# A change to a kernel

A Trainium2 kernel in raw Bass. Each change is traced through the code before it is run; then its result is given, and at the end why.

## The inputs

From the reference program:

~~~python
D_MODEL = 1024
BATCH = 1
SEQ = 1024
DEPTH = 1
HEAD_DIM = 64
BLOCK = 128
NEG_INF = -1e30
A_HEADS = 8
A_KV_HEADS = 2
A_WINDOW = 128
B_HEADS = 8
B_PATTERNS = ((128, 1), (512, 4), (2048, 16))
C_HEADS = 8
IDX_HEADS = 4
IDX_DIM = 64
TOPK_MAX = 256
D_HEADS = 8
N_BRANCH = 4
BRANCH_WIDTH = 8 * HEAD_DIM
N_ALIBI_HEADS = A_HEADS + B_HEADS + C_HEADS
D_FF = 2816
CONV_WIDTH = 3
LN_EPS = 1e-5
DEEPNORM_ALPHA = (2 * DEPTH) ** 0.25
DEEPNORM_BETA = (8 * DEPTH) ** -0.25
IN_SPLIT_SIZES = (
    A_HEADS * HEAD_DIM, A_KV_HEADS * HEAD_DIM, A_KV_HEADS * HEAD_DIM,
    B_HEADS * HEAD_DIM, B_HEADS * HEAD_DIM, B_HEADS * HEAD_DIM,
    C_HEADS * HEAD_DIM, HEAD_DIM, HEAD_DIM, IDX_HEADS * IDX_DIM, IDX_DIM, IDX_HEADS,
    D_HEADS * HEAD_DIM, D_HEADS * HEAD_DIM, D_HEADS * HEAD_DIM, D_HEADS,
)
IN_WIDTH = sum(IN_SPLIT_SIZES)
kernel_name = "hybrid_gated_parallel_mixer_deepnorm"
_drawn_inputs = setup_inputs
def setup_inputs(seed: int = 0) -> dict:
    key = jax.random.key(seed)
    ks = jax.random.split(key, 17)
    nrm = lambda k, shape, scale: jax.random.normal(k, shape, jnp.float32) * scale
    return {
        "x": nrm(ks[0], (BATCH, SEQ, D_MODEL), 1.0),
        "w_in": nrm(ks[1], (DEPTH, D_MODEL, IN_WIDTH), D_MODEL ** -0.5),
        "b_forget": jnp.linspace(1.0, 6.0, D_HEADS, dtype=jnp.float32)[None] + nrm(ks[2], (DEPTH, D_HEADS), 0.1),
        "sinks": nrm(ks[3], (DEPTH, A_HEADS), 0.5),
        "w_branch": nrm(ks[4], (DEPTH, N_BRANCH, BRANCH_WIDTH, D_MODEL), BRANCH_WIDTH ** -0.5),
        "w_gate": nrm(ks[5], (DEPTH, D_MODEL, N_BRANCH * D_MODEL), D_MODEL ** -0.5),
        "b_gate": nrm(ks[6], (DEPTH, N_BRANCH * D_MODEL), 0.1),
        "w_out": nrm(ks[7], (DEPTH, D_MODEL, D_MODEL), DEEPNORM_BETA * D_MODEL ** -0.5),
        "ln1_g": 1.0 + nrm(ks[8], (DEPTH, D_MODEL), 0.02),
        "ln1_b": nrm(ks[9], (DEPTH, D_MODEL), 0.02),
        "w_up": nrm(ks[10], (DEPTH, D_MODEL, D_FF), D_MODEL ** -0.5),
        "w_ffn_gate": nrm(ks[11], (DEPTH, D_MODEL, D_FF), D_MODEL ** -0.5),
        "conv_w": nrm(ks[12], (DEPTH, CONV_WIDTH, D_FF), CONV_WIDTH ** -0.5),
        "conv_b": nrm(ks[13], (DEPTH, D_FF), 0.02),
        "w_down": nrm(ks[14], (DEPTH, D_FF, D_MODEL), DEEPNORM_BETA * D_FF ** -0.5),
        "ln2_g": 1.0 + nrm(ks[15], (DEPTH, D_MODEL), 0.02),
        "ln2_b": nrm(ks[16], (DEPTH, D_MODEL), 0.02),
    }
def setup_inputs(seed=0):
    import zlib
    import numpy as np
    out = dict(_drawn_inputs(seed))
    spreads = {}
    factors = {'sinks': 6.62,
     'b_gate': 7.101,
     'ln1_g': 2.854,
     'ln1_b': 2.708,
     'conv_b': 8.0,
     'ln2_g': 2.863,
     'ln2_b': 2.858}
    for name, (base, spread) in spreads.items():
        noise = np.random.default_rng([zlib.crc32(name.encode()), seed]).standard_normal(out[name].shape)
        drawn = base * np.exp(spread * noise) if base else spread * noise
        out[name] = jnp.asarray(drawn.astype(out[name].dtype))
    for name, factor in factors.items():
        out[name] = (out[name] * factor).astype(out[name].dtype)
    return out
~~~

## The kernel

This version passes the check below. Parts that the changes do not touch are left out, as marked.

~~~python
import math
from contextlib import ExitStack
import numpy as np
import concourse.bass as bass
from concourse import mybir
F32 = mybir.dt.float32
F32R = mybir.dt.float32r
BF16 = mybir.dt.bfloat16
U32 = mybir.dt.uint32
U8 = mybir.dt.uint8
ALU = mybir.AluOpType
ACT = mybir.ActivationFunctionType
P = 128
D_MODEL = 1024
SEQ = 1024
NTOK = SEQ // P
NKT = D_MODEL // P
HALF = 512
HD = 64
# ... lines 20 to 23 left out
D_FF = 2816
NFF = D_FF // P
NCONV = 3
H_SLOTS = 8
LN_EPS = 1e-5
ALPHA = 2.0 ** 0.25
HUGE = 1e30
A, B, C, D = range(4)
# ... lines 32 to 44 left out
FIRST_TOPK = TOPK // P
SC_OFF = {}
# ... lines 47 to 51 left out
PT_SLOTS = 3
PROB_SLOTS = 3
# ... lines 54 to 66 left out
    def next(self, k=1):
        self.n += k
        return self.n
# ... lines 70 to 92 left out
BANK_OF = [sorted(set(_banks), key=_banks.index).index(g) for g in _banks]
# ... lines 94 to 145 left out
    at = {A: ((3, "q0", 0), (5, "q0", 1), (6, "q1", None)),
          C: ((8, "q0", 0), (14, "q0", 1), (16, "q1", None))}.get(
        br, ((3, "k0", 0), (6, "k0", 1), (10, "q0", 0), (14, "q", 1), (15, "q1", 0), (16, "k1", 0), (17, "k1", 1),
             (18, "v", 0), (21, "v", 1)))
# ... lines 150 to 174 left out
PRODUCTS = ([(0, 1), (1, 1), (0, 2), (1, 2)] + [(n, p) for n in range(2) for p in (6, 5, 7, 3, 4)]
            + [(n, p) for n in range(2, NFF) for p in (1, 6, 2, 5, 7, 3, 4)])
AT = {np_: q for q, np_ in enumerate(PRODUCTS)}
OP_SLOTS = 8
OP_EARLY = 4
OP_AHEAD = 6
# ... lines 181 to 190 stand in the diff
def pieces(n, size=HALF):
    return [(s, min(size, n - s)) for s in range(0, n, size)]
def build_layer(nc, x, w_in, b_forget, sinks, w_branch, w_gate, b_gate, w_out, ln1_g, ln1_b,
                w_up, w_ffn_gate, conv_w, conv_b, w_down, ln2_g, ln2_b, out):
    STEPS = steps()
    ctx = ExitStack()
    def sem(name):
        return ctx.enter_context(nc.semaphore(name))
    def sb(name, shape, dt=F32, scope=ctx):
        return scope.enter_context(nc.sbuf_tensor(name, shape, dt))
    with ctx:
        act_at = -(-nc.sbuf_base // 32) * 32
        act_hi = sb("act_hi", [P, NKT, SEQ], F32R)
        act_lo = sb("act_lo", [P, NKT, SEQ], F32R)
        w_raw = sb("w_raw", [P, 2, 1024])
        mid = sb("mid", [P, NKT, SEQ])
# ... lines 207 to 239 left out
        KB = 1024
        raw_at, wo_at = act_at + 64 * KB, mixer_at
        t23 = nc.alloc_sbuf_tensor_at("t23", [P, 4, 2, 2, HALF], F32R, offset=raw_at)
        gelu_s = nc.alloc_sbuf_tensor_at("gelu_s", [P, 2, SEQ], F32, offset=raw_at + 32 * KB)
        t4 = nc.alloc_sbuf_tensor_at("t4", [P, 2, 4, HALF], F32R, offset=raw_at + 40 * KB)
# ... lines 245 to 251 stand in the diff
        w_sum = nc.alloc_sbuf_tensor_at("w_sum", [P, 4, HALF], F32, offset=wo_at + 24 * KB)
        up_s = nc.alloc_sbuf_tensor_at("up_s", [P, SEQ], F32, offset=wo_at + 32 * KB)
# ... lines 254 to 269 stand in the diff
        chunk = [chunk2[:, 0:HALF], chunk2[:, HALF:1024]]
        obank = [obank2[:, 0:HALF], obank2[:, HALF:1024]]
        c_dram = nc.dram_tensor("c_forget", [HEADS, SEQ], F32, kind="Internal").ap()
# ... lines 273 to 278 stand in the diff
        late_params = sem("late_params")
# ... lines 280 to 289 left out
        turned_free = sem("turned_free")
# ... lines 291 to 294 left out
        t_lo = sem("t_lo")
# ... lines 296 to 299 left out
        op_lo = sem("op_lo")
        product_done = sem("product_done")
        first_taken = sem("first_taken")
        second_taken = sem("second_taken")
        combined = sem("combined")
        conv_set = sem("conv_set")
        conv_done = sem("conv_done")
        gelu_done = sem("gelu_done")
# ... lines 308 to 314 stand in the diff
        down_full = [sem(f"down_full{t}") for t in range(4)]
        down_free = [sem(f"down_free{t}") for t in range(4)]
# ... lines 317 to 340 left out
        split_done = sem("split_done")
# ... lines 342 to 345 left out
        ln_loaded = sem("ln_loaded")
        out_ready = sem("out_ready")
# ... lines 348 to 357 left out
        def stage(br):
            return mid[:, 3, :] if br in (B, D) else staged
        o_hi, o_lo = heads[:, 0:4, :], heads[:, 4:8, :]
# ... lines 361 to 367 stand in the diff
            if br == A:
# ... lines 369 to 384 left out
        def half_cols(h):
            return slice(h * HALF, (h + 1) * HALF)
# ... lines 387 to 395 left out
        def w_tile(src, c0, cols, kt=NKT):
# ... lines 397 to 464 left out
        def operand_source(n, p):
            if p in (1, 2):
                return up_raw[:, n % 2, (p - 1) * HALF:p * HALF]
            return gate_raw[:, n % 2, HALF:SEQ] if p == 4 else w_sum[:, SUM_OF[p], :]
        def product_place(n, p):
# ... lines 470 to 488 stand in the diff
            tiles, halves, splits, probs = (Tally(), Tally()), Tally(), Tally(), Tally()
# ... lines 490 to 694 left out
            for at, step in enumerate(STEPS):
# ... lines 696 to 819 left out
                elif kind == "up":
                    for q, (n, p) in enumerate(PRODUCTS):
# ... lines 822 to 845 left out
                        hi, lo = operand(q, 0), operand(q, 1)
                        for k in range(4):
                            cols = tokens_of(k)
                            for m, (w, part) in enumerate(((hi, 0), (hi, 1), (lo, 0))):
                                moving = tokens(p, part, k)
                                dst = place.rearrange("p (j t) -> p j t", t=P) if p in (6, 7) else place
                                last = nc.tensor.matmul(dst, w[:, cols], moving,
                                                        start=(p in (1, 6, 5) and k == 0 and m == 0),
                                                        stop=(k == 3 and m == 2),
# ... lines 855 to 889 stand in the diff
            ring = Tally()
            def load_weights(source):
                dram, kt, cols, _k = source
                g = ring.next() - 1
                if g >= 2:
                    sp.wait_ge(lo_ready, g - 1)
                at = 0
# ... lines 897 to 901 left out
            def load_up(n):
                sp.dma_start(up_raw[:, n % 2, :].rearrange("p (k c) -> p k c", c=P), w_tile(w_up[0], n * P, P)
                             ).then_inc(up_loaded[n % 2], 16)
            def load_gate(n):
# ... lines 906 to 915 stand in the diff
            def store_h(n):
# ... lines 917 to 928 stand in the diff
                sp.dma_start(mid[:, t, :], x[0, t * P:(t + 1) * P, :]).then_inc(x_loaded[t], 16)
            def forget_bias(h):
                if h == 0:
                    sp.wait_ge(c_stored, 16)
                sp.wait_ge(bias_used, h + 1)
                sp.dma_start((bias, dist)[h % 2][:, :], c_dram[h].partition_broadcast(P)
                             ).then_inc(c_bias[h % 2], 16)
            for step in STEPS[3:]:
# ... lines 937 to 957 left out
                if step[0] == "outproj":
                    for row, t in enumerate(ROWS):
                        sp.wait_ge(split_done, O_SPLITS + row + 1)
                        sp.dma_start(mid[:, row, :], x[0, t * P:(t + 1) * P, :]).then_inc(x_loaded[t], 16)
                    for n in range(2):
                        load_up(n)
                    for row, t in enumerate(ROWS):
                        if row == NTOK - 1:
                            sp.wait_ge(*outproj_done[0])
                            for n in range(2):
                                load_gate(n)
# ... lines 969 to 1005 stand in the diff
                sp.wait_ge(out_ready, NTOK + s)
                sp.dma_start(out[0, (NTOK - 1) * P:, half_cols(s)], mid[:, NTOK - 1, half_cols(s)]
                             ).then_inc(out_stored, 16)
            sp.wait_ge(out_stored, 16 * (NTOK + 1))
        @block.scalar
        def _(act):
# ... lines 1012 to 1041 left out
            def part(dst, src, func=ACT.Copy, **kw):
                nc.scalar.activation(dst, src, func, **kw).then_inc(act_part, 1)
# ... lines 1044 to 1057 left out
            def take_first(n):
                act.wait_ge(product_done, AT[n, 1] + 1)
                if n >= 2:
                    act.wait_ge(combined, 5 * (n - 2) + COMBINED[4])
                nc.scalar.activation(first_s[:, n % 2, :], product_place(n, 1), ACT.Copy).then_inc(first_taken, 1)
            def gelu(n):
                act.wait_ge(conv_done, n + 1)
                if n >= 2:
                    act.wait_ge(h_stored[n % 2], 16 * (n // 2))
                elif n == 0:
                    act.wait_ge(t_lo, 16)
                    act.wait_ge(x1_stored[NTOK - 2], 16)
# ... lines 1070 to 1089 stand in the diff
                last = nc.scalar.activation(prob_slot(br, u)[:, 0:n], prob_slot(br, u)[:, 0:n], ACT.Exp,
                                            bias=att_stat(0, u), scale=-1.0, accum_out=att_stat(1, u))
                if u % 2 == 1:
                    if br == A:
                        last = nc.scalar.activation(att_pair(2, u // 2), att_pair(0, u // 2), ACT.Exp,
                                                    bias=sink[:, h:h + 1])
                    last.then_inc(exp_done, 1)
# ... lines 1097 to 1179 left out
            for step in STEPS:
# ... lines 1181 to 1296 left out
                elif kind == "outproj":
# ... lines 1298 to 1303 left out
                    def x1_hi(row):
# ... lines 1305 to 1314 left out
                        else:
                            if j == 0:
                                act.wait_ge(lo_ready, len(ring_list))
                            else:
                                act.wait_ge(t_lo, 4 * j)
# ... lines 1320 to 1325 left out
                    for row in range(NTOK):
                        tiles[(row + 1) % 2].next()
                        if row >= 1:
# ... lines 1329 to 1335 stand in the diff
                    operands(AT[0, 5])
                    x1_hi(NTOK - 1)
                elif kind == "up":
                    for q in range(2, len(PRODUCTS)):
# ... lines 1340 to 1350 left out
                        elif p == 3:
# ... lines 1352 to 1354 left out
                            act.wait_ge(second_taken, n + 1)
                            act.wait_ge(combined, 5 * n + COMBINED[3])
                            if n >= 1:
                                act.wait_ge(h_ready, n)
                            nc.scalar.activation(conv_s[:, :], up_s[:, :], ACT.Identity, scale=convw[:, 2, n:n + 1],
# ... lines 1360 to 1388 stand in the diff
            def own(ins):
                ins.then_inc(pool_step, 1)
                pool.wait_ge(pool_step, own_steps.next())
            def split_weights(n=1):
                for _ in range(n):
# ... lines 1394 to 1396 left out
                    nc.gpsimd.tensor_tensor(split_into(1, g), w_raw[:, g % 2, 0:kt * cols],
                                            split_into(0, g).bitcast(F32),
                                            ALU.subtract).then_inc(lo_ready, 1)
            ops = Tally()
            def operands(last):
                while ops.n <= min(last, len(PRODUCTS) - 1):
                    q = ops.next() - 1
                    pool.wait_ge(op_hi, q + 1)
                    nc.gpsimd.tensor_tensor(operand(q, 1), operand_source(*PRODUCTS[q]), operand(q, 0).bitcast(F32),
                                            ALU.subtract).then_inc(op_lo, 1)
# ... lines 1407 to 1413 stand in the diff
                                        base=0, pattern=[[-1, P]], channel_multiplier=1))
# ... lines 1415 to 1436 left out
            for step in STEPS:
# ... lines 1438 to 1460 left out
                if step[0] == "outproj":
                    for j in range(4):
                        if j == 3:
                            operands(AT[0, 5])
                        for i, p in enumerate((6, 5, 7, 4)):
                            pool.wait_ge(t_hi, 4 * j + i + 1)
                            nc.gpsimd.tensor_tensor(token_block(p, 1, j), t_source(p, 2 * j + 1),
                                                    token_block(p, 0, j).bitcast(F32), ALU.subtract).then_inc(t_lo, 1)
                        if j >= 1:
                            operands(2 * j - 1)
# ... lines 1471 to 1480 stand in the diff
            chunks, obanks, parts, own_steps = Tally(), Tally(), Tally(), Tally()
            tiles, halves, pts, exps_done, keys = (Tally(), Tally()), Tally(), Tally(), Tally(), Tally()
            def own(ins):
                ins.then_inc(vec_step, 1)
                dve.wait_ge(vec_step, own_steps.next())
# ... lines 1486 to 1730 left out
            def v_lo():
                for c in range(2):
                    t = chunk_in().rearrange("p (t h c) -> p t h c", h=2, c=HD)
                    b = slice(4 * c, 4 * c + 4)
                    lo_part(v_view[:, b, :, HD:P], t, v_view[:, b, :, 0:HD]).then_inc(chunk_free, 1)
            def lo_part(dst, src, hi, waits=1):
# ... lines 1737 to 1770 stand in the diff
                    q = summed.next() - 1
                    n, p = PRODUCTS[q]
# ... lines 1773 to 1775 left out
                    a1, a2, b1, b2 = up[:, 0:HALF], up[:, HALF:SEQ], gate[:, 0:HALF], gate[:, HALF:SEQ]
                    s5, s6, s7, s3 = (w_sum[:, k, :] for k in range(4))
                    if n >= 1:
                        dve.wait_ge(op_lo, AT[n - 1, {6: 5}.get(p, p)] + 1)
# ... lines 1780 to 1806 left out
            for step in STEPS:
# ... lines 1808 to 1992 left out
                elif kind == "up":
# ... lines 1994 to 2002 left out
                    for q in range(4, len(PRODUCTS)):
# ... lines 2004 to 2027 left out
                        elif p == 4:
# ... lines 2029 to 2033 left out
                            for back in (1, 2):
                                ins = nc.vector.scalar_tensor_tensor(
                                    conv_s[:, back:SEQ], up_s[:, 0:SEQ - back],
                                    convw[:, NCONV - 1 - back, n:n + 1], conv_s[:, back:SEQ], ALU.mult, ALU.add)
                                if back == 1:
# ... lines 2039 to 2083 stand in the diff
    out = []
    pv, banks = 0, 2
# ... lines 2086 to 2111 left out
~~~

## The check

Each version is built for the chip and then run in the instruction-level simulator with its race detector on. The run must end, and the outputs must be finite and agree with the reference within bounds. A version can fail by a data race, a semaphore race, a deadlock, NaN or inf, wrong values, a read of memory that it has not written, or a refusal by the build. The simulator fills memory that was never written with NaN and refuses most reads of bytes that still belong to an earlier tile.

## Change 1, to the kernel above

~~~diff
--- before.py
+++ after.py
@@ -181,10 +181,20 @@
 SUM_OF = {5: 0, 6: 1, 7: 2, 3: 3}
 COMBINED = {6: 1, 5: 2, 7: 3, 3: 4, 4: 5}
 LAST = NFF - 1
-DN_SLOTS = 6
-DN_AHEAD = 4
-DN_TAIL = 5
-NORMED = [NFF + 5 + 4 * t for t in range(4)]
+KFF = NFF // 2
+DN_PRODUCTS = (6, 1, 7, 2, 4, 5, 3)
+DN_PLACE = {6: 0, 7: 0, 4: 0, 3: 0, 1: 1, 2: 1, 5: 1}
+NDOWN = KFF * len(DN_PRODUCTS)
+DN_ADDED = {6: ((1, 0),), 1: ((0, 1), (1, 0), (1, 1)), 7: ((1, 1),), 2: ((0, 0),), 4: ((0, 1),),
+            5: ((1, 1), (1, 0)), 3: ((1, 0),)}
+DN_FIRST = ((6, (1, 0)), (1, (0, 1)), (1, (1, 1)), (2, (0, 0)))
+NORMED = [5 * KFF + 2 + 3 * t for t in range(4)]
+DN_SUM = {5: 0, 6: 1, 7: 2, 3: 3, 4: 3}
+DN_SLOTS = 12
+DN_RAW = 4
+DN_AHEAD = 8
+DN_TAIL = 6
+ROWS_AT = [12, 14, 16, 18, 3, 5, 7, 9]
 T_MADE = {5: 1, 6: 2, 7: 3, 4: 4}
 ROWS = [t + 4 * u for t in range(4) for u in range(2)]
 OUT_ORDER = [(row, range(s, s + 4)) for s in (0, 4) for row in range(2)] + [(row, range(NKT)) for row in range(2, NTOK)]
@@ -245,7 +255,7 @@
         h_in = nc.alloc_sbuf_tensor_at("h_in", [P, 2, NKT, SEQ], F32, offset=act_at)
         op_early = nc.alloc_sbuf_tensor_at("op_early", [P, OP_EARLY, 2, HALF], F32R, offset=wo_at + 64 * KB)
         up_raw = nc.alloc_sbuf_tensor_at("up_raw", [P, 2, 1024], F32, offset=wo_at + 80 * KB)
-        dn_hi = nc.alloc_sbuf_tensor_at("dn_hi", [P, 2, 1024], F32R, offset=wo_at + 88 * KB)
+        dn_hi = nc.alloc_sbuf_tensor_at("dn_hi", [P, 4, HALF], F32R, offset=wo_at + 88 * KB)
         t_sum = nc.alloc_sbuf_tensor_at("t_sum", [P, 2, HALF], F32, offset=wo_at + 97 * KB)
         op_late = nc.alloc_sbuf_tensor_at("op_late", [P, OP_SLOTS - OP_EARLY, 2, HALF], F32R, offset=wo_at)
         gate_raw = nc.alloc_sbuf_tensor_at("gate_raw", [P, 2, 1024], F32, offset=wo_at + 16 * KB)
@@ -254,16 +264,17 @@
         gate_s = nc.alloc_sbuf_tensor_at("gate_s", [P, SEQ], F32, offset=wo_at + 36 * KB)
         conv_s = nc.alloc_sbuf_tensor_at("conv_s", [P, SEQ], F32, offset=wo_at + 40 * KB)
         first_s = nc.alloc_sbuf_tensor_at("first_s", [P, 2, HALF], F32, offset=wo_at + 44 * KB)
-        dn_raw = nc.alloc_sbuf_tensor_at("dn_raw", [P, 2, 1024], F32, offset=wo_at + 48 * KB)
-        dn_more = nc.alloc_sbuf_tensor_at("dn_more", [P, 2, 2, 1024], F32R, offset=wo_at + 64 * KB)
-        dn_last = nc.alloc_sbuf_tensor_at("dn_last", [P, 2, 2, 1024], F32R, offset=raw_at + 40 * KB)
-        dn_lo = nc.alloc_sbuf_tensor_at("dn_lo", [P, 2, 1024], F32R, offset=wo_at + 56 * KB)
+        row_stat = nc.alloc_sbuf_tensor_at("row_stat", [P, NTOK, 24], F32, offset=wo_at + 44 * KB)
+        dn_raw = nc.alloc_sbuf_tensor_at("dn_raw", [P, DN_RAW, HALF], F32, offset=wo_at + 48 * KB)
+        dn_more = nc.alloc_sbuf_tensor_at("dn_more", [P, 4, 2, HALF], F32R, offset=wo_at + 64 * KB)
+        dn_last = nc.alloc_sbuf_tensor_at("dn_last", [P, 4, 2, HALF], F32R, offset=raw_at + 40 * KB)
+        dn_lo = nc.alloc_sbuf_tensor_at("dn_lo", [P, 4, HALF], F32R, offset=wo_at + 56 * KB)
+        dn_sums = nc.alloc_sbuf_tensor_at("dn_sums", [P, 4, HALF], F32, offset=wo_at + 56 * KB)
         projection = ExitStack()
         wo_late = sb("wo_late", [P, 2, 4, D_MODEL], F32R, projection)
         wo_early = sb("wo_early", [P, 2, 4, D_MODEL], F32R, projection)
         projection.close()
         ln_gb = {1: (bias, dist), 2: (conv_s, up_s)}
-        h_hi, h_lo = act_hi[:, :, 0:HALF], act_lo[:, :, 0:HALF]
         pair = [ctx.enter_context(nc.psum_tensor(f"pair{k}", [P, 1024], F32)) for k in range(2)]
         chunk2 = ctx.enter_context(nc.psum_tensor("chunk2", [P, 1024], F32))
         obank2 = ctx.enter_context(nc.psum_tensor("obank2", [P, 1024], F32))
@@ -273,6 +284,7 @@
         merged_dram = nc.dram_tensor("merged_sum", [len(SPILLED), P, SEQ], F32, kind="Internal").ap()
         x1_dram = nc.dram_tensor("x1_rows", [SEQ, D_MODEL], F32, kind="Internal").ap()
         h_dram = nc.dram_tensor("hidden", [D_FF, SEQ], F32, kind="Internal").ap()
+        down_dram = nc.dram_tensor("down_sums", [NFF, P, 4 * HALF], F32, kind="Internal").ap()
         x_loaded = [sem(f"x_loaded{t}") for t in range(NTOK)]
         forget_set = sem("forget_set")
         params_loaded = sem("params_loaded")
@@ -308,7 +320,10 @@
         h_ready = sem("h_ready")
         h_stored = [sem(f"h_stored{k}") for k in range(2)]
         h_loaded = [sem(f"h_loaded{k}") for k in range(H_SLOTS)]
-        dn_loaded = [sem(f"dn_loaded{k}") for k in range(2)]
+        dn_loaded = [sem(f"dn_loaded{k}") for k in range(DN_RAW)]
+        sum_loaded = sem("sum_loaded")
+        down_summed = sem("down_summed")
+        sums_stored = sem("sums_stored")
         dn_hi_ready = sem("dn_hi_ready")
         dn_lo_ready = sem("dn_lo_ready")
         down_used = sem("down_used")
@@ -361,7 +376,9 @@
         ring_list = []
         split_order = []
         tile_released = []
-        def ln_stat(t):
+        def ln_stat(t, which):
+            if which == 2:
+                return row_stat[:, t, :]
             return stat[:, 16 + 24 * (t % 2):40 + 24 * (t % 2)]
         def prob_slot(br, u):
             k, w = u // 2 % PROB_SLOTS, u % 2
@@ -470,19 +487,35 @@
             w = n % 2
             return (pair[1][:, half_cols(w)], pair[0][:, half_cols(w)], obank[w])[PLACE[p]]
         outproj_done = []
+        SUM_STEPS = ({5: 2, 7: 2}, {2: 2, 5: 1, 7: 1}, {2: 2, 5: 2})
+        early_down = [(LAST, p) for p in (2, 5, 7, 3)]
         def x_bank(n):
             return (chunk, obank)[n // 2 % 2][n % 2]
         def h_slot(n):
-            return h_in[:, n // 4 % 2, n % 4, HALF:SEQ]
-        down_banks = (pair[1], chunk2, obank2, pair[0])
+            return h_in[:, n // 4 % 2, n % 4, 0:HALF]
+        def h_parts(n):
+            s = n % H_SLOTS
+            return [both[:, 4 + s, 0:HALF] if s < 4 else both[:, s - 4, HALF:SEQ] for both in (act_hi, act_lo)]
+        down_places = ((pair[1][:, half_cols(0)], pair[1][:, half_cols(1)], chunk[0], chunk[1]),
+                       (pair[0][:, half_cols(0)], pair[0][:, half_cols(1)], obank[0], obank[1]))
+        def down_reads(i, t):
+            return sum(len(DN_ADDED[p]) for p in DN_PRODUCTS[:i + 1])
         def down_released(n):
-            return (down_full[3], 2) if n == NFF - 1 else (down_used, n + (n < NFF))
+            i, k = n // KFF, n % KFF
+            return (down_full[3], i + 1) if k == KFF - 1 else (down_used, n - i + 1)
         def down_weights(n):
             s = n % DN_SLOTS
-            if s < 2:
+            if s < 4:
                 return dn_hi[:, s, :], dn_lo[:, s, :]
-            both = (dn_more, dn_last)[s // 2 - 1]
-            return both[:, s % 2, 0, :], both[:, s % 2, 1, :]
+            both = (dn_more, dn_last)[s // 4 - 1]
+            at = (s + 2 * (s < 8)) % 4
+            return both[:, at, 0, :], both[:, at, 1, :]
+        def summed_tile(n):
+            if n == LAST:
+                return [w_sum[:, 0:2, :], w_sum[:, 2:4, :]]
+            if n == LAST - 1:
+                return [tile[:, 0, :].rearrange("p (s x) -> p s x", s=2) for tile in (gate_raw, up_raw)]
+            return [dn_sums[:, 0:2, :], dn_sums[:, 2:4, :]]
         @block.tensor
         def _(pe):
             ring, chunks, obanks, pvs = Tally(), Tally(), Tally(), Tally()
@@ -855,35 +888,36 @@
                                                         skip_group_check=p in (2, 7, 4, 3))
                         last.then_inc(product_done, 1)
                 elif kind == "down":
-                    for half in range(2):
-                        together = NFF - DN_TAIL * half
-                        order = [(t, (k,), (0, HALF)) for k in range(together) for t in range(4)]
-                        order += [(t, range(together, NFF), (s,)) for t in range(4 * half) for s in (0, HALF)]
+                    for at_product, p in enumerate(DN_PRODUCTS):
+                        banks = down_places[DN_PLACE[p]]
+                        together = KFF - DN_TAIL if p == DN_PRODUCTS[-1] else KFF
+                        order = [(t, (k,)) for k in range(together) for t in range(4)]
+                        order += [(t, range(together, KFF)) for t in range(4) if together < KFF]
                         rows = {}
-                        for t, ks, ss in order:
-                            if ks[0] == 0 and half == 0:
-                                pe.wait_ge(*((second_taken, NFF), (turned_free, 4), (combined, 5 * LAST + COMBINED[3]),
-                                             (combined, 5 * NFF))[t])
+                        for t, ks in order:
+                            if ks[0] == 0 and at_product == 0:
+                                pe.wait_ge(*((second_taken, NFF) if t < 2 else (turned_free, 4)))
+                            elif ks[0] == 0 and at_product == 1:
+                                pe.wait_ge(combined, 5 * NFF)
                             elif ks[0] == 0:
-                                pe.wait_ge(down_free[t], 1)
+                                pe.wait_ge(down_free[t], down_reads(at_product - 2, t))
                             for k in ks:
-                                n = half * NFF + k
+                                n = at_product * KFF + k
                                 if k not in rows:
                                     pe.wait_ge(dn_hi_ready, n + 1)
                                     pe.wait_ge(dn_lo_ready, n + 1)
                                     pe.wait_ge(split_done, splits.next())
                                     rows[k] = down_weights(n)
                                 hi, lo = rows[k]
-                                slot = n % H_SLOTS
-                                for s in ss:
-                                    for m, (l, r) in enumerate(((h_hi, hi), (h_hi, lo), (h_lo, hi))):
-                                        last = nc.tensor.matmul(down_banks[t][:, s:s + HALF],
-                                                                l[:, slot, t * P:(t + 1) * P], r[:, s:s + HALF],
-                                                                start=(k == 0 and m == 0),
-                                                                stop=(k == NFF - 1 and m == 2))
-                                    if k == NFF - 1:
-                                        last.then_inc(down_full[t], 1)
-                                if t == 3 and k < together and k < NFF - 1:
+                                h_hi, h_lo = h_parts(n)
+                                for m, (l, r) in enumerate(((h_hi, hi), (h_hi, lo), (h_lo, hi))):
+                                    last = nc.tensor.matmul(banks[t], l[:, t * P:(t + 1) * P], r,
+                                                            start=(p in (6, 1, 5, 3) and k == 0 and m == 0),
+                                                            stop=(k == KFF - 1 and m == 2),
+                                                            skip_group_check=p in (7, 4, 2))
+                                if k == KFF - 1:
+                                    last.then_inc(down_full[t], 1)
+                                elif t == 3 and k < together:
                                     last.then_inc(down_used, 1)
         @block.sync
         def _(sp):
@@ -906,10 +940,33 @@
                 sp.dma_start(gate_raw[:, n % 2, :].rearrange("p (k c) -> p k c", c=P),
                              w_tile(w_ffn_gate[0], n * P, P)).then_inc(gate_loaded[n % 2], 16)
             def load_down(n):
-                k = n % NFF
-                if n >= 2:
-                    sp.wait_ge(dn_lo_ready, n - 1)
-                sp.dma_start(dn_raw[:, n % 2, :], w_down[0, k * P:(k + 1) * P, :]).then_inc(dn_loaded[n % 2], 16)
+                p, k = DN_PRODUCTS[n // KFF], n % KFF
+                if n >= DN_RAW:
+                    sp.wait_ge(dn_lo_ready, n - DN_RAW + 1)
+                if p in (1, 2, 4):
+                    row = (k + (p != 1) * KFF) * P
+                    src = w_down[0, row:row + P, half_cols(p == 4)]
+                else:
+                    sp.wait_ge(sums_stored, 32 * (k + 1))
+                    src = down_dram[k, :, half_cols(DN_SUM[p])]
+                sp.dma_start(dn_raw[:, n % DN_RAW, :], src).then_inc(dn_loaded[n % DN_RAW], 16)
+            def load_sum_inputs(n):
+                if n >= 1:
+                    sp.wait_ge(down_summed, 4 * n)
+                flat = t_sum[:, :, :].rearrange("p s x -> p (s x)")
+                if n < KFF:
+                    sp.dma_start(flat, w_down[0, n * P:(n + 1) * P, :]).then_inc(sum_loaded, 16)
+                    sp.dma_start(dn_raw[:, 0:2, :].rearrange("p s x -> p (s x)"),
+                                 w_down[0, (n + KFF) * P:(n + KFF + 1) * P, :]).then_inc(sum_loaded, 16)
+                else:
+                    k = n - KFF
+                    sp.wait_ge(h_stored[k % 2], 16 * (k // 2 + 1))
+                    sp.dma_start(flat, h_dram[k * P:(k + 1) * P, :]).then_inc(sum_loaded, 16)
+            def store_sums(n):
+                sp.wait_ge(down_summed, 4 * (n + 1))
+                for s, tile in enumerate(summed_tile(n)):
+                    sp.dma_start(down_dram[n, :, s * SEQ:(s + 1) * SEQ].rearrange("p (s x) -> p s x", s=2), tile
+                                 ).then_inc(sums_stored, 16)
             def store_out(t):
                 sp.wait_ge(out_ready, t + 1)
                 sp.dma_start(out[0, t * P:(t + 1) * P, :], mid[:, t, :]).then_inc(out_stored, 16)
@@ -917,12 +974,17 @@
                 sp.wait_ge(h_ready, n + 1)
                 sp.dma_start(h_dram[n * P:(n + 1) * P, :], gelu_s[:, n % 2, :]).then_inc(h_stored[n % 2], 16)
             def load_h(n):
-                half, k = n // NFF, n % NFF
+                p, k = DN_PRODUCTS[n // KFF], n % KFF
                 if n >= H_SLOTS:
                     sp.wait_ge(split_done, DOWN_SPLITS + n - H_SLOTS + 1)
-                sp.wait_ge(h_stored[k % 2], 16 * (k // 2 + 1))
-                sp.dma_start(h_slot(n), h_dram[k * P:(k + 1) * P, half_cols(half)]
-                             ).then_inc(h_loaded[n % H_SLOTS], 16)
+                if p in (1, 2, 3):
+                    row = k + (p != 1) * KFF
+                    sp.wait_ge(h_stored[row % 2], 16 * (row // 2 + 1))
+                    src = h_dram[row * P:(row + 1) * P, half_cols(p == 3)]
+                else:
+                    sp.wait_ge(sums_stored, 32 * (KFF + k + 1))
+                    src = down_dram[KFF + k, :, half_cols(DN_SUM[p])]
+                sp.dma_start(h_slot(n), src).then_inc(h_loaded[n % H_SLOTS], 16)
             load_weights(ring_sources(STEPS[1])[0])
             ring.next()
             for t in range(4, NTOK):
@@ -969,37 +1031,45 @@
                         sp.wait_ge(x1_ready, row + 1)
                         sp.dma_start(x1_dram[t * P:(t + 1) * P, :], mid[:, row, :]).then_inc(x1_stored[row], 16)
                 if step[0] == "up":
-                    load_down(0)
-                    load_down(1)
+                    sp.wait_ge(t_lo, 16)
+                    load_sum_inputs(0)
                     for n in range(NFF):
                         if n + 2 < NFF:
                             sp.wait_ge(op_lo, AT[n, 4] + 1)
                             load_up(n + 2)
                             load_gate(n + 2)
                         if n == LAST:
-                            sp.wait_ge(product_done, AT[LAST, 5] + 1)
+                            sp.wait_ge(product_done, AT[LAST, 1] + 1)
                             for m in range(H_SLOTS):
                                 load_h(m)
-                        else:
+                        if n >= 1:
+                            load_sum_inputs(n)
+                            store_sums(n - 1)
+                        if n == KFF + 1:
+                            for m in range(DN_RAW):
+                                load_down(m)
+                        if n < LAST:
                             store_h(n)
                 if step[0] == "down":
-                    for n in range(2 * NFF):
-                        if n + 2 < 2 * NFF:
-                            load_down(n + 2)
-                        if n + H_SLOTS < 2 * NFF:
-                            load_h(n + H_SLOTS)
-                        if n == 3:
+                    for n in range(NDOWN):
+                        if n + DN_RAW < NDOWN:
+                            load_down(n + DN_RAW)
+                        if n >= 1 and n + H_SLOTS <= NDOWN:
+                            load_h(n + H_SLOTS - 1)
+                        if n == 1:
                             store_h(LAST)
-                        if n - 4 in NORMED:
-                            store_out(NORMED.index(n - 4))
-                        t = n - 4
-                        if 0 <= t < NTOK:
+                            store_sums(LAST)
+                        if n in ROWS_AT:
+                            t = ROWS_AT.index(n)
                             sp.wait_ge(product_done, len(PRODUCTS))
                             sp.wait_ge(x1_stored[ROWS.index(t)], 16)
                             if t >= 6:
+                                sp.wait_ge(down_summed, 4 * NFF)
                                 for k in range(2):
                                     sp.wait_ge(h_stored[k], 16 * (NFF // 2))
                             sp.dma_start(mid[:, t, :], x1_dram[t * P:(t + 1) * P, :]).then_inc(x_loaded[t], 16)
+                        if n - 9 in NORMED:
+                            store_out(NORMED.index(n - 9))
             for t in range(4, NTOK - 1):
                 store_out(t)
             for s in range(2):
@@ -1070,20 +1140,22 @@
                     act.wait_ge(x1_stored[NTOK - 1], 16)
                 nc.scalar.activation(gelu_s[:, n % 2, :], conv_s[:, :], ACT.Gelu_apprx_tanh).then_inc(gelu_done, 1)
             def split_down(n):
-                act.wait_ge(dn_loaded[n % 2], 16 * (n // 2 + 1))
+                act.wait_ge(dn_loaded[n % DN_RAW], 16 * (n // DN_RAW + 1))
                 if n >= DN_SLOTS:
                     act.wait_ge(*down_released(n - DN_SLOTS))
-                elif n >= 2:
-                    act.wait_ge(product_done, len(PRODUCTS))
-                nc.scalar.activation(down_weights(n)[0], dn_raw[:, n % 2, :], ACT.Copy).then_inc(dn_hi_ready, 1)
-            def ln_root(t):
+                elif n >= 4:
+                    act.wait_ge(product_done, len(PRODUCTS) if n >= 6 else AT[LAST, 1] + 1)
+                nc.scalar.activation(down_weights(n)[0], dn_raw[:, n % DN_RAW, :], ACT.Copy).then_inc(dn_hi_ready, 1)
+            def ln_root(t, which):
                 act.wait_ge(vec_part, vparts.next())
-                part(ln_stat(t)[:, 4:5], ln_stat(t)[:, 3:4], ACT.Sqrt)
+                part(ln_stat(t, which)[:, 4:5], ln_stat(t, which)[:, 3:4], ACT.Sqrt)
             def split_h(n):
                 if n >= H_SLOTS:
                     act.wait_ge(*down_released(n - H_SLOTS))
+                elif n in (0, 4):
+                    act.wait_ge(product_done, AT[LAST, 5 if n else 2] + 1)
                 act.wait_ge(h_loaded[n % H_SLOTS], 16 * (n // H_SLOTS + 1))
-                part(h_hi[:, n % H_SLOTS, :], h_slot(n))
+                part(h_parts(n)[0], h_slot(n))
             def exps(br, pr, u):
                 h, e, i, k0, n = units_of(br, pr)[u]
                 act.wait_ge(pair_free[0], tiles[0].next())
@@ -1329,7 +1401,7 @@
                             x1_hi(row - 1)
                         if row == NTOK - 1:
                             take_first(0)
-                        ln_root(row)
+                        ln_root(row, 1)
                         if row in (5, 6):
                             operands(2 * row - 9)
                     take_first(1)
@@ -1360,29 +1432,31 @@
                                                  bias=convb[:, n:n + 1]).then_inc(conv_set, 1)
                         elif p == 4:
                             if n == LAST:
-                                split_h(2)
-                                split_h(3)
+                                for m in range(2, 6):
+                                    split_h(m)
                             if n in (0, LAST):
                                 gelu(n)
-                        if (n, p) in ((LAST - 1, 6), (LAST - 1, 5)):
-                            split_down(p == 5)
+                        if (n, p) in early_down:
+                            split_down(early_down.index((n, p)))
                 elif kind == "down":
                     for n in range(4, H_SLOTS):
-                        split_h(n)
-                    act.wait_ge(h_ready, NFF)
-                    act.dma_start(conv_s[:, :], ln2_g[0].partition_broadcast(P)).then_inc(ln_loaded, 16)
-                    act.dma_start(up_s[:, :], ln2_b[0].partition_broadcast(P)).then_inc(ln_loaded, 16)
-                    for n in range(2, DN_AHEAD):
+                        if n >= 6:
+                            split_h(n)
                         split_down(n)
-                    for n in range(2 * NFF):
-                        if n + DN_AHEAD < 2 * NFF:
+                    assert DN_AHEAD == H_SLOTS and len(early_down) == 4
+                    for n in range(NDOWN):
+                        if n + DN_AHEAD < NDOWN:
                             split_down(n + DN_AHEAD)
-                        if n + H_SLOTS < 2 * NFF:
+                        if n + H_SLOTS < NDOWN:
                             split_h(n + H_SLOTS)
-                        if n + 3 in NORMED:
-                            ln_root(NORMED.index(n + 3))
+                        if n == 2 * KFF:
+                            act.wait_ge(h_ready, NFF)
+                            act.dma_start(conv_s[:, :], ln2_g[0].partition_broadcast(P)).then_inc(ln_loaded, 16)
+                            act.dma_start(up_s[:, :], ln2_b[0].partition_broadcast(P)).then_inc(ln_loaded, 16)
+                        if n - 1 in NORMED:
+                            ln_root(NORMED.index(n - 1), 2)
                     for t in range(4, NTOK):
-                        ln_root(t)
+                        ln_root(t, 2)
         @block.gpsimd
         def _(pool):
             ring, sums, own_steps = Tally(), Tally(), Tally()
@@ -1407,7 +1481,9 @@
             def split_down(n):
                 pool.wait_ge(dn_hi_ready, n + 1)
                 hi, lo = down_weights(n)
-                nc.gpsimd.tensor_tensor(lo, dn_raw[:, n % 2, :], hi.bitcast(F32),
+                if n == 0:
+                    pool.wait_ge(sums_stored, 32 * (LAST - 1))
+                nc.gpsimd.tensor_tensor(lo, dn_raw[:, n % DN_RAW, :], hi.bitcast(F32),
                                         ALU.subtract).then_inc(dn_lo_ready, 1)
             own(nc.gpsimd.memset(ident[:], 0.0))
             own(nc.gpsimd.affine_select(out=ident[:], in_=ident[:], compare_op=ALU.not_equal, fill=1.0,
@@ -1471,10 +1547,8 @@
                 if step[0] == "up":
                     for q in range(len(PRODUCTS)):
                         operands(q)
-                        if PRODUCTS[q] in ((LAST, 6), (LAST, 2)):
-                            split_down(PRODUCTS[q][1] == 2)
                 if step[0] == "down":
-                    for n in range(2, 2 * NFF):
+                    for n in range(NDOWN):
                         split_down(n)
         @block.vector
         def _(dve):
@@ -1737,34 +1811,73 @@
                 for _ in range(waits):
                     act_wrote()
                 return nc.vector.scalar_tensor_tensor(dst, src, 1.0, hi.bitcast(F32), ALU.mult, ALU.subtract)
-            def ln_partial(t, s):
-                own(nc.vector.bn_stats(ln_stat(t)[:, 8 + 6 * s:14 + 6 * s], mid[:, t, half_cols(s)]))
-            def ln_variance(t):
-                st = ln_stat(t)
+            def ln_partial(t, s, which):
+                own(nc.vector.bn_stats(ln_stat(t, which)[:, 8 + 6 * s:14 + 6 * s], mid[:, t, half_cols(s)]))
+            def ln_variance(t, which):
+                st = ln_stat(t, which)
                 own(nc.vector.bn_aggr(st[:, 0:2], st[:, 8:20]))
                 nc.vector.tensor_scalar(st[:, 3:4], st[:, 1:2], LN_EPS, None, ALU.add).then_inc(vec_part, 1)
-            def ln_sums(t):
-                ln_partial(t, 0)
-                ln_partial(t, 1)
-                ln_variance(t)
+            def ln_sums(t, which):
+                ln_partial(t, 0, which)
+                ln_partial(t, 1, which)
+                ln_variance(t, which)
             def centred(t, which, cols=slice(0, SEQ)):
-                return nc.vector.scalar_tensor_tensor(mid[:, t, cols], mid[:, t, cols], ln_stat(t)[:, 0:1],
-                                                      ln_gb[which][0][:, cols], ALU.subtract, ALU.mult)
-            def ln_inverse(t):
+                return nc.vector.scalar_tensor_tensor(mid[:, t, cols], mid[:, t, cols],
+                                                      ln_stat(t, which)[:, 0:1], ln_gb[which][0][:, cols], ALU.subtract, ALU.mult)
+            def ln_inverse(t, which):
                 act_wrote()
-                own(nc.vector.reciprocal(ln_stat(t)[:, 2:3], ln_stat(t)[:, 4:5]))
+                own(nc.vector.reciprocal(ln_stat(t, which)[:, 2:3], ln_stat(t, which)[:, 4:5]))
             def scaled(t, which, cols=slice(0, SEQ)):
-                return nc.vector.scalar_tensor_tensor(mid[:, t, cols], mid[:, t, cols], ln_stat(t)[:, 2:3],
-                                                      ln_gb[which][1][:, cols], ALU.mult, ALU.add)
+                return nc.vector.scalar_tensor_tensor(mid[:, t, cols], mid[:, t, cols],
+                                                      ln_stat(t, which)[:, 2:3], ln_gb[which][1][:, cols], ALU.mult, ALU.add)
             def layer_norm(t, which):
-                ln_sums(t)
+                ln_sums(t, which)
                 own(centred(t, which))
-                ln_inverse(t)
+                ln_inverse(t, which)
                 return scaled(t, which)
             def split_h(n):
-                lo_part(h_lo[:, n % H_SLOTS, :], h_slot(n), h_hi[:, n % H_SLOTS, :]).then_inc(split_done, 1)
+                hi, lo = h_parts(n)
+                lo_part(lo, h_slot(n), hi).then_inc(split_done, 1)
             def minus(dst, a, b, op=ALU.subtract):
                 return nc.vector.scalar_tensor_tensor(dst, a, 1.0, b, ALU.mult, op)
+            def operand_sums():
+                for n in range(NFF):
+                    first, out = t_sum[:, :, :], summed_tile(n)
+                    if n < KFF:
+                        second = dn_raw[:, 0:2, :]
+                        dve.wait_ge(sum_loaded, 32 * (n + 1))
+                    else:
+                        second = gelu_s[:, n % 2, :].rearrange("p (s x) -> p s x", s=2)
+                        dve.wait_ge(sum_loaded, 16 * (KFF + n + 1))
+                        dve.wait_ge(h_ready, n + 1)
+                    if n == LAST:
+                        dve.wait_ge(op_lo, AT[LAST, 3] + 1)
+                    elif n == LAST - 1:
+                        dve.wait_ge(op_lo, AT[n, 4] + 1)
+                    elif n >= 1:
+                        dve.wait_ge(sums_stored, 32 * n)
+                    (a1, b1), (a2, b2) = ([tile[:, s, :] for s in range(2)] for tile in (first, second))
+                    s5, s6, s7, s_last = (out[s // 2][:, s % 2, :] for s in range(4))
+                    if n < KFF:
+                        minus(s5, b1, b2, ALU.add).then_inc(down_summed, 1)
+                    else:
+                        minus(s5, b1, a1).then_inc(down_summed, 1)
+                    yield
+                    if n < KFF:
+                        minus(s7, a1, b1).then_inc(down_summed, 1)
+                    else:
+                        minus(s7, b2, b1).then_inc(down_summed, 1)
+                    yield
+                    dve.wait_ge(down_summed, 4 * n + 1)
+                    if n < KFF:
+                        minus(s6, s5, a1).then_inc(down_summed, 1)
+                    else:
+                        minus(s6, b2, s5).then_inc(down_summed, 1)
+                    yield
+                    dve.wait_ge(down_summed, 4 * n + 3)
+                    minus(s_last, a2, s6).then_inc(down_summed, 1)
+                    yield
+            summing = operand_sums()
             summed = Tally()
             def weight_sums(last):
                 while summed.n <= min(last, len(PRODUCTS) - 1):
@@ -2039,45 +2152,65 @@
                                     own(ins)
                             ins.then_inc(conv_done, 1)
                         weight_sums(q + OP_AHEAD + 1)
+                        for _step in range(SUM_STEPS[min(max(n - 1, 0), 1) + (n == LAST)].get(p, 0) if n else 0):
+                            next(summing)
+                    split_h(4)
+                    split_h(5)
                     gated_h(LAST)
                 elif kind == "down":
-                    def residual(t, s=None):
-                        dve.wait_ge(x_loaded[t], 48)
-                        dve.wait_ge(down_full[t % 4], 2 * (t // 4) + (2 if s is None else 1 + s))
-                        cols = slice(0, SEQ) if s is None else half_cols(s)
-                        nc.vector.scalar_tensor_tensor(mid[:, t, cols], mid[:, t, cols], ALPHA,
-                                                       down_banks[t % 4][:, cols],
-                                                       ALU.mult, ALU.add).then_inc(down_free[t % 4], 1)
-                        dve.wait_ge(down_free[t % 4], t // 4 + 1 + (s or 0))
-                    for n in range(4, H_SLOTS):
+                    def add_product(i, t):
+                        p = DN_PRODUCTS[i]
+                        place = down_places[DN_PLACE[p]][t]
+                        dve.wait_ge(down_full[t], i + 1)
+                        for tokens_half, s in DN_ADDED[p]:
+                            row = mid[:, 4 * tokens_half + t, half_cols(s)]
+                            if (p, (tokens_half, s)) in DN_FIRST:
+                                dve.wait_ge(x_loaded[4 * tokens_half + t], 48)
+                                nc.vector.scalar_tensor_tensor(row, row, ALPHA, place, ALU.mult, ALU.add
+                                                               ).then_inc(down_free[t], 1)
+                            else:
+                                minus(row, row, place, ALU.add).then_inc(down_free[t], 1)
+                    def added(t):
+                        dve.wait_ge(down_free[t], adds[t])
+                    adds = [0] * 4
+                    for _step in range(4):
+                        next(summing)
+                    for n in range(6, H_SLOTS):
                         split_h(n)
-                    for n in range(2 * NFF):
-                        if n == NFF - 1:
-                            for t in range(4):
-                                residual(t)
-                        if n + H_SLOTS < 2 * NFF:
+                    for n in range(NDOWN):
+                        if n + H_SLOTS < NDOWN:
                             split_h(n + H_SLOTS)
-                        if n + 4 in NORMED:
-                            ln_sums(NORMED.index(n + 4))
-                        if n + 3 in NORMED:
+                        i, t = n // KFF - 1, n % KFF
+                        if i >= 0 and t < 4:
+                            if i >= 1:
+                                added(t)
+                            add_product(i, t)
+                            adds[t] = down_reads(i, t)
+                        if n in NORMED:
+                            t = NORMED.index(n)
+                            added(t)
+                            ln_sums(t, 2)
+                        if n - 1 in NORMED:
                             dve.wait_ge(ln_loaded, 64)
-                            own(centred(NORMED.index(n + 3), 2))
-                            ln_inverse(NORMED.index(n + 3))
-                        if n + 2 in NORMED:
-                            scaled(NORMED.index(n + 2), 2).then_inc(out_ready, 1)
-                    for t in range(4, NTOK - 1):
-                        residual(t)
-                        layer_norm(t, 2).then_inc(out_ready, 1)
-                    t = NTOK - 1
-                    for s in range(2):
-                        residual(t, s)
-                        ln_partial(t, s)
-                    ln_variance(t)
-                    for s in range(2):
-                        own(centred(t, 2, half_cols(s)))
-                    ln_inverse(t)
-                    for s in range(2):
-                        scaled(t, 2, half_cols(s)).then_inc(out_ready, 1)
+                            own(centred(NORMED.index(n - 1), 2))
+                            ln_inverse(NORMED.index(n - 1), 2)
+                        if n - 2 in NORMED:
+                            scaled(NORMED.index(n - 2), 2).then_inc(out_ready, 1)
+                    for t in range(4, NTOK):
+                        added(t - 4)
+                        ln_partial(t, 1, 2)
+                    for t in range(4, NTOK):
+                        add_product(len(DN_PRODUCTS) - 1, t - 4)
+                        adds[t - 4] = down_reads(len(DN_PRODUCTS) - 1, t - 4)
+                        added(t - 4)
+                        ln_partial(t, 0, 2)
+                        ln_variance(t, 2)
+                        cols = [half_cols(s) for s in range(2)] if t == NTOK - 1 else [slice(0, SEQ)]
+                        for c in cols:
+                            own(centred(t, 2, c))
+                        ln_inverse(t, 2)
+                        for c in cols:
+                            scaled(t, 2, c).then_inc(out_ready, 1)
 def bank_closes(br, j, c):
     return BANK_EDGE[j][1] and c == len(group_chunks(br, j)) - 1
 def released_chunks():
~~~

### Trace

1. The hunks, in order.
 - Constants: KFF=11, seven down products with NDOWN=77, DN_SLOTS=12, DN_RAW=4, and new tables.
 - Buffers: `dn_hi`, `dn_lo`, `dn_raw`, `dn_more` and `dn_last` are re-cut to 512 columns. `dn_sums` is new over `dn_lo`, and `row_stat` is new over `first_s`. `h_slot` and `h_parts` move within the act tiles.
 - DRAM and semaphores: `down_dram`, `sum_loaded`, `down_summed`, `sums_stored`, and four `dn_loaded`.
 - PE: seven accumulation runs over two sets of four banks.
 - Sync: sum-input loads, sum stores, and new h, weight and row loads.
 - ACT and Pool: new split order and a Pool wait on `sums_stored`.
 - DVE: `operand_sums`, `add_product`, and a new norm schedule.

2. Is the algebra right? Let A be h and B be w_down, in 2x2 blocks. The h sums are s5=A21-A11, s7=A22-A21, s6=A22-s5 and last=A12-s6. The weight sums are s5=B12+B22, s7=B11-B12, s6=s5-B11 and last=B21-s6. `DN_ADDED` with the shared banks gives C12=P1+P6+P7+P4. P1+P6+P7 is A11B12+A11B22+(A22-A21)B22, and P4=(A12-A22+A21-A11)B22 leaves A11B12+A12B22. C22 uses P5 instead of P4 and yields A21B12+A22B22. C21=P6+P1+P5+P3 yields A21B11+A22B21. C11=P1+P2. `load_down` picks B11, B21, B22 for 1, 2, 4, and `load_h` picks A11, A12, A22 for 1, 2, 3. The values are right.

3. Are the PSUM banks safe? Place 0 is pair[1] and chunk; place 1 is pair[0] and obank, one 512-column bank each. `start` is set for 6, 1, 5 and 3; 7, 4 and 2 continue. Product 2 in order (p=7) waits for `down_reads(0)`=1, and product 3 (p=2) waits for 4, so the DVE reads finish before that bank is written again. The first entries wait for `second_taken`, `turned_free` and `combined`=110. Closed by those waits.

4. Do the slot releases count correctly? `down_used` rises ten times a product, and `n-i+1` equals 10i+k+1. For k=10 the wait is `down_full[3]`, i+1. In product 3, k runs together to 4; the largest release asked for is n=68 (k=2) for h and n=64 for weights. No missing increment arises.

5. Do the early weight slots overwrite live operands? PRODUCTS has 154 entries and AT[21,1]=147. n=4,5 use `dn_more` places 2 and 3, the bytes of early operand slots 2 and 3, holding q=146 and 147. The wait is `AT[LAST, 1] + 1`=148. n=6,7 take places 0,1 (q=152,153) after 154. n=8..11 in `dn_last` cover t4, also after 154. Safe.

6. Does h overwrite tokens? `h_slot` fills k-tiles 0..3, columns 0:512, after product (LAST,1). The split for n=0..3 fills k-tiles 4..7, columns 0:512, after (LAST,2). n=4..7 fill columns 512: after (LAST,5). `token_block` is left out, so the correspondence is not fully visible; the old slots at 512: also waited for (LAST,5), which is consistent.

7. Are the mid rows first-touched correctly? Rows 4..7 are loaded at n=3,5,7,9 and first used at n=11..14 by P6. Rows 0..3 are loaded at 12..18 and first used at 22. Rows 6 and 7 share bytes with `gelu_s`, and wait for `down_summed` 88 and both `h_stored` at 176. ALPHA is applied once per quarter: (1,0), (0,1), (1,1), (0,0). Norms start at n=57, 60, 63, 66, after P4 is added at 55..58. Row 3's final addition precedes 66.

8. Do the sum loads race? `load_sum_inputs(n)` waits for `down_summed` 4n. Sums 0..10 await 32(n+1), sums 11..21 await 16(n+12), ending at 528=22*16+11*16. Each load is gated by the previous sum, so each `sum_loaded` target is the total issued. `dn_raw` becomes weight staging at n=12, after `down_summed` 48. Closed.

9. Is every `sums_stored` target equally unambiguous? `store_sums(n)` issues two DMAs, 32 in all. For ordinary tiles, `dve.wait_ge(sums_stored, 32 * n)` precedes sum n, so store n-1 has landed before store n can be issued. Through store 19 this chain holds: sum 19 awaits 608. The eight early `load_h` calls need at most 32*19=608, which is settled before store 19 starts.

10. What happens at n=20? The branch is `elif n == LAST - 1: dve.wait_ge(op_lo, AT[n, 4] + 1)`, so the `sums_stored` wait is skipped. Sync issues store 19 in its trip 20. In trip 21 it waits for at most 608, then `down_summed` 84, and issues store 20. Nothing printed makes store 20 wait until count 640. Up to 672 is then issued, with 19 and 20 possibly in flight together.

11. Who waits at 640? Pool does, with `pool.wait_ge(sums_stored, 32 * (LAST - 1))`, before writing `dn_lo` over `dn_sums`, the bytes store 19 reads. Some of store 20's increments can fill the count while a share of store 19 is outstanding. `load_h(8)`, which reads down_dram[19], has the same target. "DMA: Bandwidth & Descriptors" in the Trainium skill states that completion is not FIFO per issuing engine, and that two in-flight DMAs sharing a semaphore can satisfy a wait early.

12. Does n=21 repeat it? Sum 21 writes `w_sum` and waits only for `op_lo`. At down trip 1, sync waits for 640 in `load_h(8)`, then issues `store_sums(LAST)`. At trip 2, `load_h(9)` awaits 672 while 704 is issued. Store 21's increments can stand in for store 20's, and down_dram[20] is what is read. `load_h(10)` awaits 704, the full total, and is sound.

13. Can another path order these? `load_sum_inputs(20)` was issued before store 19, so its arrival proves nothing. Product and `op_lo` progress do not depend on the stores. Pool's own 640 wait is downstream of nothing that gates store 20. Some vector and ACT lines are left out, but printed sync issues store 20 on `down_summed` alone, and sum 20's printed waits name no store.

14. Weighing. Algebra, banks and releases hold. The weak place is the shared `sums_stored` count at 640 and 672. Stores are far apart in time, so values would likely come out right; an ordering check should object to a wait that different DMA increments can meet. The doubt is how strictly same-queue DMAs are treated. The forecast is a semaphore race.

Verdict before the run: it fails with a semaphore race (chance of passing: 42 in 100).

### Result

The version failed with a semaphore race.

~~~text
SemaphoreRace: SP (I-13303) increments semaphore 166:sums_stored from 640 to 656 and is not ordered after Pool (I-18376)'s wait for it >= 640, which can be met by SP (I-13278) (incremented it to 624), SP (I-13279) (incremented it to 640) and also by SP (I-13279) (incremented it to 640) and this update: on hardware the wait may pass after either.
~~~

## Trying a fix

Steps 10 and 11 found this: I-13278 and I-13279 are store 19, reaching 624 and 640; I-13303 is store 20's first DMA, and I-18376 is Pool's wait. Step 12's 672 target has the same slip. Each store must follow its predecessor's completion, so the wait belongs in `store_sums`.

~~~diff
--- before.py
+++ after.py
@@ -964,4 +964,6 @@
                     sp.dma_start(flat, h_dram[k * P:(k + 1) * P, :]).then_inc(sum_loaded, 16)
             def store_sums(n):
+                if n >= 1:
+                    sp.wait_ge(sums_stored, 32 * n)
                 sp.wait_ge(down_summed, 4 * (n + 1))
                 for s, tile in enumerate(summed_tile(n)):
~~~

Stores 20 and 21 now start only after 640 and 672, so their increments follow everything that Pool and `load_h` count at those targets. Only multiples of 32 are awaited, so a store's two DMAs may finish in either order. The awaited stores are already issued and nothing holds them back, so no deadlock cycle arises. Main risk: a later fault in the down step that this race hid. Chance of passing: 83 in 100.

The patched version passed the check.

The run confirms that the extra wait in `store_sums` closes the reported race; the patched version was not run on a chip. It cures the fault. It gives up the overlap of store 20 with 19 and of 21 with 20, and holds SP's later loads behind them; for stores 1 to 19 it repeats an order that DVE's wait gives. The 672 target is mended by the same lines, but not tested alone.

## Why change 1 failed

An increment that a wait did not count is safe when it is ordered after the wait, or after the increments that the wait counted. Store 20's first increment was ordered neither after Pool's wait for 640 nor after the two increments of store 19 that this wait counts. No earlier order protected these lines, since the sum stores and their semaphore are new.

The chip is exposed too: the DMA page of the Trainium skill says that DMAs in flight on one semaphore can satisfy a wait early. No run shown here shows that damage.

The trace in hindsight. The forecast was right. Steps 10 and 11 decided it, and the message shows that very pair.

Step 12 is false in "waits only for `op_lo`": sum 21 also waits for `sum_loaded` 528 and `h_ready` 22, though neither waits for store 20. Step 4 is false in "`down_used` rises ten times a product": the last product raises it five times.

Step 13 is too wide in "Product and `op_lo` progress do not depend on the stores": the DVE queue that makes the weight sums also waits for `sums_stored`, up to 608. In the up step the sentence holds only for stores 19 and later. It is also wrong that Pool's 640 wait is downstream of nothing that gates store 20: sum 20 waits for an `op_lo` count that Pool reaches before that wait. Neither slip orders store 20 after store 19 or after Pool's wait.

The second exposure in step 12, `load_h(9)` at 672, was never reported by a run; in the patched version store 21 waits for that count before it is issued. Step 6 rested partly on left-out `token_block` lines, and step 14's "values would likely come out right" is a guess. The result settles its doubt about same-queue DMAs: being issued in order by SP did not make these DMAs ordered for the checker.

To carry over. When one semaphore counts a series of DMAs, check at every trip, special-cased last trips included, each wait that does not count the next DMA. That DMA's increments must be ordered after the wait, or after the increments that the wait counts.
